# A change to a kernel

A Trainium2 kernel in raw Bass. Each change is traced through the code before it is run; then its result is given, and at the end why.

## The inputs

From the reference program:

~~~python
D_MODEL = 1024
BATCH = 1
SEQ = 128
DEPTH = 2
DEC_BATCH = 1
DEC_SEQ = 512
PAST_LEN = 128
GRID_W = 64
EPS = 1e-6
HG_HEADS = 8
HG_DK = 64
HG_DV = 64
HG_CHUNK = 32
FORGET_FLOOR = 1e-6
MLA_HEADS = 8
MLA_Q_LORA = 384
MLA_KV_LORA = 256
MLA_NOPE = 64
MLA_ROPE = 32
MLA_V = 64
MLA_SCALE = (MLA_NOPE + MLA_ROPE) ** -0.5
ROPE_AXIS_DIM = MLA_ROPE // 2
ROPE_BASE = 10000.0
Q_BLOCK = 128
MIX_WIDTH = HG_HEADS * HG_DV + MLA_HEADS * MLA_V
IN_WIDTHS = (HG_HEADS * HG_DK, HG_HEADS * HG_DK, HG_HEADS * HG_DK, HG_HEADS * HG_DV, HG_HEADS * HG_DV, MLA_Q_LORA, MLA_KV_LORA, MLA_ROPE)
IN_WIDTH = 3 * HG_HEADS * HG_DK + 2 * HG_HEADS * HG_DV + MLA_Q_LORA + MLA_KV_LORA + MLA_ROPE
PEER_HEADS = 8
PEER_NKEYS = 128
PEER_EXPERTS = PEER_NKEYS * PEER_NKEYS
PEER_DQ = 256
PEER_TOPK = 16
TOK_BLOCK = 128
kernel_name = 'hymba_hgrn2_mla_peer_diffusion_step'
~~~

The reference program's inputs, by name, type and shape:

~~~text
x_prompt: float32 [1, 128, 1024]
x_sample: float32 [1, 512, 1024]
cache_ckv: float32 [1, 2, 128, 256]
cache_kpe: float32 [1, 2, 128, 32]
state_hgrn: float32 [1, 2, 2, 8, 64, 64]
c: float32 [1, 1024]
c_ctx: float32 [1024]
w_ada: float32 [2, 1024, 6144]
b_ada: float32 [2, 6144]
norm_mix: float32 [2, 1024]
w_in: float32 [2, 1024, 3232]
hgrn_lb_logits: float32 [2, 2, 512]
hgrn_norm: float32 [2, 64]
mla_q_norm: float32 [2, 384]
mla_wqb: float32 [2, 384, 768]
mla_kv_norm: float32 [2, 256]
mla_wkvb: float32 [2, 256, 1024]
w_out: float32 [2, 1024, 1024]
norm_ffn: float32 [2, 1024]
peer_wq: float32 [2, 1024, 2048]
peer_keys: float32 [2, 2, 8, 128, 128]
peer_u: float32 [2, 16384, 1024]
peer_v: float32 [2, 16384, 1024]
final_norm: float32 [1024]
~~~

## The kernel

This version passes the check below. Parts that the changes do not touch are left out, as marked.

~~~python
from contextlib import ExitStack
import numpy as np
import concourse.bass as bass
from concourse import mybir
ALU = mybir.AluOpType
ACT = mybir.ActivationFunctionType
AX = mybir.AxisListType
F32 = mybir.dt.float32
I32 = mybir.dt.int32
U32 = mybir.dt.uint32
U8 = mybir.dt.uint8
P = 128
D = 1024
KC = D // P
# ... lines 15 to 19 left out
PASSES = [(g, l) for l in range(DEPTH) for g in range(2)]
NT = [TILES[g] for g, _ in PASSES]
U0 = [sum(NT[:p]) for p in range(4)]
NU = sum(NT)
H, DK = 8, 64
QL, KVL, ROPE, DQ = 384, 256, 32, 96
SCALE = float(64 + 32) ** -0.5
NK, TOPK = 128, 16
EXPERTS = NK * NK
N_IN, N_OUT, N_WQ = 26, 8, 16
N_ADA, SECT = 48, 8
WR = 3
# ... lines 32 to 38 stand in the diff
NG = P // WG
WCH = 2
HB = P // 2
NCU = H * TOPK // CU
NCV = H * TOPK // CV
# ... lines 44 to 56 left out
def modulations(l, lo, hi):
    out = []
    for j in range(lo, hi):
        out.append((("ada", l, j), 1.5))
        if j % (3 * SECT) == 2 * SECT - 1:
            out.append((("adafin", l, j // (3 * SECT)), 1))
    return out
def norms(p, b):
    out = []
    for t in range(*BATCHES[p][b]):
        out += [(("rms", p, t, 0), 4), (("norm", p, t, 0), 4)]
    return out
def projections(p, b, lo=0, hi=N_IN):
    t0, t1 = BATCHES[p][b]
    out = [(("inp", p, b, j), 2 * max(1, (t1 - t0) * 0.9)) for j in range(lo, hi)]
    if hi == N_IN:
        out.append((("fgate", p, b), 4))
        out += [(("small", p), 0)] if b == 0 else []
        out += [(("rows", p), 0), (("latn", p), 3 + 3 * NT[p])] if b == len(BATCHES[p]) - 1 else []
    return out
def late_projections(p):
    tiles = [(("inc", p, j, t), 2.2) for j in range(LATE, N_IN) for t in range(NT[p])]
    return tiles, [(("small", p), 0), (("rows", p), 0), (("latn", p), 15)]
def scans(p, t0, t1):
    return [(("hg", p, t, m), 4) for t in range(t0, t1) for m in range(LV)]
def keys_values(p):
    nt, g = NT[p], PASSES[p][0]
    out = [(("wb", p), 0), (("stores", p), 0)] if p else []
    if g:
        out += [(("hgS", p), 5)] + [(("hgo", p, t), 2) for t in range(nt)]
    return out + [(("latT", p), 3 * nt), (("kn", p), 20 if g else 6), (("va", p), 9 if g else 2)]
def outputs(p):
    return [(("hgfin", p, t), 4) for t in range(NT[p])]
def attention(p, t):
    out = [(("q", p, t), 8), (("sc", p, t, 0), 2), (("sc", p, t, 1), 2), (("pt", p, t, 0), 2)]
    for hh in range(H):
        if hh + 2 < H:
            out.append((("sc", p, t, hh + 2), 2))
        out.append((("pv", p, t, hh), 1))
        if hh + 1 < H:
            out.append((("pt", p, t, hh + 1), 2))
    return out
def served(p, t):
    return (t, t + 1) if (p, t) in SHARED else (t,)
def joined(p, t):
    tiles = served(p, t)
    return [(("outp", p, t, i), 5 * len(tiles)) for i in range(N_OUT // WCH)] \
        + [step for a in tiles for step in ((("rms", p, a, 1), 4), (("norm", p, a, 1), 6))]
# ... lines 105 to 112 left out
def opened(p):
    steps, heads = searched(p, 0), choice(p, 0)
    half = N_WQ // WCH // 2
    first, second, scores = steps[:half], steps[half:2 * half], steps[2 * half:]
    return joined(p, 0) + first + scores[:1] + heads[:1] + second[:2] + heads[1:2] + second[2:] + scores[1:]
def spread(a, b, until=1.0):
    def placed(steps):
        total, at, out = sum(us for _, us in steps), 0.0, []
        for step, us in steps:
            out.append(((at + us / 2) / total, step))
            at += us
        return out
    merged = sorted([(x, 0, i, step) for i, (x, step) in enumerate(placed(a))]
                  + [(x * until, 1, i, step) for i, (x, step) in enumerate(placed(b))])
    return [step for _, _, _, step in merged]
def spread_pairs(a, b):
    return [(step, 3) for step in spread(a, b)]
def chosen_and_read(p, t, beside):
    u = U0[p] + t
    heads = choice(p, t)
    share = TOPK // CU
    out = []
    for hh in range(2, H):
        out += [(("u", u, c), 2.6) for c in range((hh - 2) * share, (hh - 1) * share)] + [heads[hh]]
    return spread(out + [heads[H]], beside), [(("u", u, c), 1) for c in range((H - 2) * share, NCU)]
def plan():
    def alone(steps):
        return [step for step, _ in steps]
# ... lines 141 to 153 stand in the diff
    ahead = {1: spread_pairs(attention(1, 0), outputs(1)) + [(("keys", 1), 0)] + opened(1)}
    prompt_q = queries(2, 0)
    beside_u = {0: [(("fgate", 1, 0), 4)] + spread_pairs(scans(1, 0, 1), late[:cut]), 1: searched(1, 1)[:-2],
                2: spread_pairs(attention(1, 3), modulations(1, N_ADA // 2, N_ADA)) + queries(1, 2),
                3: keys_values(2) + spread_pairs(attention(2, 0), outputs(2)) + [(("keys", 1), 0), (("score", 1, 3, 0), 3), (("score", 1, 3, 1), 3)],
                4: norms(3, 0) + projections(3, 0),
                5: norms(3, 1) + projections(3, 1) + scans(3, 3, 4) + keys_values(3)[:6],
                6: searched(3, 1)[:-2], 7: attention(3, 3) + joined(3, 2)}
    last = scans(1, 3, 4)
    beside_v = {0: spread_pairs(scans(1, 1, 3), late[cut:]) + last[:3] + latents + last[3:] + keys_values(1),
                1: queries(1, 1)[-2:] + spread_pairs(choice(1, 1), spread_pairs(modulations(1, 0, N_ADA // 2), attention(1, 2))),
                2: spread_pairs(choice(1, 2), norms(2, 0) + projections(2, 0, 0, 20)) + projections(2, 0, 20)
                + scans(2, 0, 1),
                3: [(("keys", 2), 0)] + spread_pairs(choice(1, 3), prompt_q[:-2]) + prompt_q[-2:] + choice(2, 0),
                4: scans(3, 0, 3),
                5: keys_values(3)[6:] + spread_pairs(attention(3, 0), outputs(3)) + [(("keys", 3), 0)] + opened(3),
                6: queries(3, 1)[-2:] + spread_pairs(choice(3, 1), attention(3, 2)), 7: searched(3, 2) + choice(3, 2),
# ... lines 171 to 173 left out
    for u in range(NU):
        out += alone(ahead.get(u, []))
        rest = [(("u", u, c), 1) for c in range(NCU)]
        if u in entry:
            steps, rest = chosen_and_read(*entry[u])
# ... lines 179 to 181 left out
        out += spread(rest, beside_u.get(u, []), dense.get(u, 1.0))
        out.append(("gelu", u))
        out += spread([(("v", u, c), 1) for c in range(NCV)], beside_v[u], dense.get(u, 1.0))
        out.append(("fin", u))
    return out + [("y", NU - 1)]
PLAN = plan()
# ... lines 188 to 192 left out
def raises(step):
    name, a = step[0], step[1:]
    if name == "ada":
        pieces = int(a[1] % SECT > 0) + int(a[1] % SECT == SECT - 1)
# ... lines 197 to 199 left out
    if name == "norm":
        n = 4 if a[2] else 2
        return {"tp": n, "te": n}
    if name == "rms":
        return {"ms": 1, "rt": 1, "xn": 1}
    if name in ("inp", "inc"):
# ... lines 206 to 214 left out
    if name == "fgate":
# ... lines 216 to 270 left out
    for step in PLAN + [("end",)]:
# ... lines 272 to 276 left out
PLACE = {step: k for k, step in enumerate(PLAN)}
def before(k, name):
    return TALLY[k].get(name, 0)
def after(step, name):
    return TALLY[PLACE[step] + 1].get(name, 0)
def weight_tiles():
    out = []
    for k, step in enumerate(PLAN):
        name, a = step[0], step[1:]
        it, wu = before(k, "it"), before(k, "wu")
# ... lines 287 to 302 left out
        for i, (array, index) in enumerate(srcs):
            last = raises(step).get("it", 0) if name in ("outp", "wq") else 1
            if name == "inc":
                last = after(("inc", a[0], a[1], NT[a[0]] - 1), "it") - it
# ... lines 307 to 311 left out
    for k, step in enumerate(PLAN):
        if step[0] in ("u", "v"):
# ... lines 314 to 319 left out
EARLY = sum(k < PLACE["score", 0, 0, 0] for _, _, _, k in WEIGHTS)
def weight_slots():
    slots, turns, olds, last, count = [], [], [], {}, {}
    for n in range(len(WEIGHTS)):
        slot = n % WE if n < EARLY else n % WR
# ... lines 325 to 332 left out
def gather_slots():
    slots, turns, olds, last, count = [], [], [], {}, {}
    for n, (u, _, _, _) in enumerate(GATHERS):
        slot = n % GF if u == 0 else n % GR
# ... lines 337 to 346 left out
def build(nc, A, O):
    with ExitStack() as ctx:
        def sb(name, shape, dt=F32):
            return ctx.enter_context(nc.sbuf_tensor(name, shape, dt))
# ... lines 351 to 354 left out
        x = sb("x", [P, 5, D])
        gate = sb("gate", [P, D // 2])
# ... lines 357 to 363 left out
        wqb = sb("wqb", [P, 3, H * DQ])
# ... lines 365 to 367 left out
        sigq = U[:, 0:6144].rearrange("p (a t) -> p a t", t=DEC)
        Kt = U[:, 6144:7168].rearrange("p (d g t) -> p d g t", d=2, t=P)
        wqbf = wqb[:, :, :].rearrange("p a b -> p (a b)")
        Asb = hflat[:, 3072:4096].rearrange("p (a t) -> p a t", t=P)
        hT1 = hflat[:, 2048:3072].rearrange("p (c t) -> p c t", t=P)
# ... lines 373 to 380 stand in the diff
        o = sb("o", [P, 4, 512])
        lat = sb("lat", [P, 2976])
        cq = lat[:, 0:1536].rearrange("p (t n) -> p t n", n=QL)
        ckv = lat[:, 1536:2816].rearrange("p (t n) -> p t n", n=KVL)
# ... lines 385 to 389 left out
        PT1 = hflat[:, 1536:2816].rearrange("p (b a t) -> p b a t", b=2, t=P)
        idxf = lat[:, 2816:2944]
        xn = sb("xn", [P, D])
        rt = xn[:, 0:256].rearrange("p (i n) -> p i n", i=4)
# ... lines 394 to 401 stand in the diff
        mT0 = wqbf[:, 0:1024].rearrange("p (c t) -> p c t", t=P)
        cqT0 = ring[:, GR - 1, 0:QL].rearrange("p (c t) -> p c t", t=P)
# ... lines 404 to 410 stand in the diff
        S = sb("S", [P, 2, 4, DK])
        ident = sb("ident", [P, P])
        mk = sb("mk", [P, 6, HB], U8)
        one = sb("one", [P, 1])
# ... lines 415 to 420 left out
        bada = sb("bada", [P, DEPTH, N_ADA])
        nrm = sb("nrm", [P, DEPTH, 2, KC])
        mods = sb("mods", [P, DEPTH, N_ADA, 2])
# ... lines 424 to 427 left out
        hrow = sb("hrow", [P, DEPTH, DK])
        frow = U[:, 0:D]
        yt = U[:, D:3 * D].rearrange("p (b d) -> p b d", b=2)
# ... lines 431 to 436 left out
        ri = sb("ri", [P, H])
# ... lines 438 to 454 left out
        acc = ps("acc", [P, D])
        tb = ps("tb", [P, 2, 512])
# ... lines 457 to 465 left out
        s_w = [sem(f"s_w{i}") for i in range(WE)]
# ... lines 467 to 473 left out
        s_g = [sem(f"s_g{i}") for i in range(GR)]
        c_dve = sem("c_dve")
        C = {name: sem("s_" + name) for name in (
            "it",
            "ia",
            "id",
            "tp",
            "te",
# ... lines 482 to 516 left out
        rest = [(staged.rearrange("p (d m t) -> p d m t", d=2, t=HB), A["masks"]), (x[:, 1:5, :], A["x"][:, 1:5, :]),
# ... lines 518 to 538 left out
        def turned_queries(p):
            return QT if p else QT0
# ... lines 541 to 558 left out
        def state_in(p, t, d, nt):
            first = t == 0 if d == 0 else t == nt - 1
# ... lines 561 to 564 left out
        def _(sp):
# ... lines 566 to 568 left out
            for k, step in enumerate(PLAN):
# ... lines 570 to 586 left out
                elif name == "small":
                    p, = a
                    g, l = PASSES[p]
                    if g:
                        sp.wait_ge(C["it"], after(("score", p - 1, NT[p - 1] - 1, 1), "it"))
                        sp.wait_ge(C["tk"], U0[p])
                        sp.wait_ge(C["tp"], after(("soft", U0[p] - 1), "tp"))
# ... lines 594 to 596 left out
                elif name == "rows":
                    p, = a
                    if p:
                        sp.wait_ge(C["it"], after(("inc", p, N_IN - 1, NT[p] - 1) if p == 1 else
# ... lines 601 to 604 left out
                elif name == "wb":
                    p, = a
                    g, l = PASSES[p]
                    if p:
                        sp.wait_ge(C["it"], after(("hg", p, NT[p] - 1, LV - 1), "it"))
                    sp.dma_start(wkvb[:, :, :], A["wkvb"][l]).then_inc(s_wb, 16)
                    sp.dma_start(wqb[:, :, :], A["wqb"][l]).then_inc(s_wb, 16)
                elif name == "stores":
                    p, = a
                    g, l = PASSES[p]
                    if not g:
                        sp.wait_ge(C["ia"], after(("hg", p, 0, LV - 1), "ia"))
                        sp.dma_start(O["state"][l], products_home(p)[1][:, :, 0, :].rearrange("p d (g n) -> p d g n", n=DK))\
                            .then_inc(s_Sst, 16)
                        sp.wait_ge(C["cn"], after(("latn", p), "cn"))
                        sp.dma_start(O["ckv"][l], ckv[:, 0, :]).then_inc(s_out, 16)
                        sp.dma_start(O["kpe"][l], kpe[:, 0, :]).then_inc(s_out, 16)
                elif name == "keys":
                    last = max(i for i in range(k) if PLAN[i][0] in ("va", "score"))
                    sp.wait_ge(C["it"], before(last + 1, "it"))
                    sp.dma_start(keysT, A["keys"][PASSES[a[0]][1]]).then_inc(s_keys, 16)
                elif name == "y":
                    i = a[0] - (NU - 5)
                    if i == 0:
                        sp.wait_ge(C["it"], after(("sc", 3, NT[3] - 1, H - 1), "it"))
# ... lines 630 to 638 left out
        def _(pool):
            pool.iota(iota16[:, :], [[1, TOPK]], base=0, channel_multiplier=0,
                      allow_small_or_imprecise_dtypes=True).then_inc(s_const, 16)
            for n, (u, col, table, _) in enumerate(GATHERS):
                if table == "peer_u":
                    rows = eidx[:, u % 3, col:col + 1]
                    if col % TOPK == 0:
                        pool.wait_ge(C["eh"], H * u + col // TOPK + 1)
                else:
                    rows = eidxT[:, u % 3, token(col):token(col) + 1]
                    if col == 0:
                        pool.wait_ge(C["te"], after(("soft", u), "te"))
                if n == 0:
                    pool.wait_ge(C["it"], after(("score", 0, 0, 0), "it"))
# ... lines 653 to 656 left out
                elif u:
                    pool.wait_ge(C["it"], after(("hgo", 1, NT[1] - 1), "it"))
                pool.indirect_dma_start(ring[:, G_SLOT[n], :], None, A[table],
                                        bass.IndirectOffsetOnAxis(ap=rows, axis=0),
                                        ).then_inc(s_g[G_SLOT[n]], 16)
        def landed(eng, table, u, col):
            n = GATHER_AT[table, u, col]
            eng.wait_ge(s_g[G_SLOT[n]], 16 * G_TURN[n])
            return ring[:, G_SLOT[n], :]
        @block.tensor
        def _(pe):
# ... lines 668 to 670 left out
            items, banks = [], []
# ... lines 672 to 677 left out
            def pair(by):
                n = len(items)
                if n >= 2:
                    pe.wait_ge(C[items[n - 2][0]], items[n - 2][1])
                freed[by] += 1
                items.append((by, freed[by]))
# ... lines 684 to 691 left out
            def transposes(pieces):
                b = bank("te")
                for i, piece in enumerate(pieces):
                    m = piece.shape[1]
                    ins = nc.tensor.transpose(tb[0:m, b, i * P:(i + 1) * P], piece, ident[:, :])
                ins.then_inc(C["tp"], 1)
            def copied():
                pe.wait_ge(C["te"], freed["te"])
            def gate_row(which, g, l):
                b = pair("ia")
                pe.wait_ge(C["id"], after(("ada", l, (3 * which + 3) * SECT - 1), "id"))
# ... lines 703 to 707 left out
            def norm(k, p, t, which):
                pe.wait_ge(C["xn"], before(k, "xn"))
                for i in range(2):
                    transposes([xn[:, (4 * i + c) * P:(4 * i + c + 1) * P] for c in range(4)])
                if which:
                    copied()
                    for i in range(2):
# ... lines 715 to 721 stand in the diff
                h = normed_in(p, b)
                if j < 12:
                    n = (t1 - t0) * P
                    for c in range(KC):
                        ins = nc.tensor.matmul(out[:, 0:n], wt[:, c, :], h[:, c, 0:n],
                                               start=(c == 0), stop=(c == KC - 1))
                else:
                    m = P if j < N_IN - 1 else ROPE
# ... lines 730 to 734 left out
            def project_late(k, p, j, t):
# ... lines 736 to 739 left out
                m = P if j < N_IN - 1 else ROPE
# ... lines 741 to 744 left out
            def recurrence(k, p, t, m):
                lv = before(PLACE["hg", p, t, 0], "lv")
                cols = slice(t * P, (t + 1) * P)
                rows = [slice(0, 64), slice(64, 128)]
# ... lines 749 to 751 left out
                if m == 0:
                    pe.wait_ge(C["hk"], before(k, "hk") + int(not same_batch(p, t - 1, t)))
                    out = pair("id")
                    for gg in range(4):
                        for d in range(2):
                            for e, r in enumerate(rows):
# ... lines 758 to 763 left out
                if m < LV - 1:
# ... lines 765 to 767 left out
                    for gg in range(4):
                        for e, r in enumerate(rows):
# ... lines 770 to 776 left out
                pe.wait_ge(C["id"], after(("hg", p, t, MERGED), "id"))
                pe.wait_ge(C["ia"], after(("hg", p, t, LV - 2), "ia"))
                for hh in range(H):
                    gg, e = hh // 2, hh % 2
                    ins = nc.tensor.matmul(out[:, hh * DK:(hh + 1) * DK], gated[:, 4 * e + gg, :],
                                           V[:, t, hh * DK:(hh + 1) * DK], start=True, stop=True)
# ... lines 783 to 787 left out
                for d in range(2):
                    for gg in range(4):
                        for e in range(2):
                            hh = 2 * gg + e
                            at = 512 + 256 * d + gg * DK
                            ins = nc.tensor.matmul(out[64 * e:64 * e + 64, at:at + DK], KTn[:, d, gg, 64 * e:64 * e + 64],
                                                   V[:, t, hh * DK:(hh + 1) * DK], start=True, stop=True)
                ins.then_inc(C["it"], 1)
            def from_state(k, p, t):
# ... lines 797 to 799 left out
                for hh in range(H):
                    gg, e = hh // 2, hh % 2
                    r = slice(64 * e, 64 * e + 64)
                    for d in range(2):
                        ins = nc.tensor.matmul(out[:, 512 * e + gg * DK:512 * e + (gg + 1) * DK],
# ... lines 805 to 807 left out
            def latents_T(k, p):
                g = PASSES[p][0]
                pe.wait_ge(C["cn"], after(("latn", p), "cn"))
# ... lines 811 to 816 left out
            def keys_T(k, p):
                keys = (NT[p] + PASSES[p][0]) * P
                keyed = latents_home(p)[1]
                pe.wait_ge(s_wb, 32 * (p + 1))
                for hh in range(H):
                    b = pair("ia")
                    for k0 in range(0, keys, 512):
                        kn = min(512, keys - k0)
                        for c in range(2):
                            ins = nc.tensor.matmul(b[0:64, k0:k0 + kn], wkvb[:, c, hh * P:hh * P + 64],
                                                   keyed[:, c, k0:k0 + kn], start=(c == 0), stop=(c == 1))
# ... lines 828 to 838 left out
            def queries(k, p, t):
# ... lines 840 to 848 left out
                for i in range(2):
                    transposes([qn[:, (4 * i + c) * DQ:(4 * i + c + 1) * DQ] for c in range(4)])
                copied()
            def scores(k, p, t, hh):
                keys = (NT[p] + PASSES[p][0]) * P
# ... lines 854 to 860 stand in the diff
                kt_n = NT[p] + PASSES[p][0]
                rows = probabilities(p, t)[0][:, hh % 2, :]
                pe.wait_ge(C["ia"], after(("sc", p, t, hh), "ia"))
                transposes([rows[:, a * P:(a + 1) * P] for a in range(min(4, kt_n))])
                if kt_n > 4:
                    transposes([rows[:, 4 * P:5 * P]])
            def head(k, p, t, hh):
                kt_n = NT[p] + PASSES[p][0]
                b = bank("td")
# ... lines 870 to 876 stand in the diff
                tiles = served(p, t)
                if i * WCH % 8 == 0:
                    open_pair = [pair(by) for _ in tiles]
                for j in range(i * WCH, (i + 1) * WCH):
                    wt = wtile()
                    for a, out in zip(tiles, open_pair):
# ... lines 883 to 886 left out
                        elif a == tiles[-1]:
                            ins.then_inc(C["wu"], 1)
            def output(k, p, t, i):
                if i == 0:
                    g, l = PASSES[p]
                    gate_row(0, g, l)
                    pe.wait_ge(C["hg"], before(k, "hg"))
# ... lines 894 to 900 stand in the diff
            def peer_queries(k, p, t, i):
                project_chunk(p, t, i, "ia", lambda out, w, m, c: nc.tensor.matmul(
                    out, w, m, start=(c == 0), stop=(c == KC - 1)))
            def sub_key_scores(k, p, t, i):
# ... lines 905 to 911 left out
            def modulation(k, l, j):
# ... lines 913 to 924 left out
                if j % SECT:
                    pe.wait_ge(C["ia"], done - 1)
                    columns(j - 1)
                if j % SECT == SECT - 1:
                    pe.wait_ge(C["ia"], done)
                    columns(j)
            def sum_v(k, u, c):
# ... lines 932 to 936 left out
                rows = [landed(pe, "peer_v", u, col) for col in cols]
                for half in range(2):
                    for col, row in zip(cols, rows):
# ... lines 940 to 958 left out
            do = {"norm": norm, "inp": project, "inc": project_late, "hg": recurrence, "hgo": from_state, "latT": latents_T, "kn": keys_T,
# ... lines 960 to 965 left out
        def _(act):
# ... lines 967 to 969 left out
            def got_pair(n):
                act.wait_ge(C["it"], n + 1)
                return pp[:, n % 2, :]
            def copy(dst, src, **kw):
                return nc.scalar.activation(dst, src, ACT.Copy, **kw)
# ... lines 975 to 979 left out
            def norm(k, p, t, which):
                g, l = PASSES[p]
                if t == 0:
                    act.wait_ge(C["mods"], after(("adafin", l, which), "mods"))
# ... lines 984 to 1027 left out
            def project_late(k, p, j, t):
# ... lines 1029 to 1032 left out
                elif j < 23:
                    ins = copy(cq[:, t, (j - 20) * P:(j - 19) * P], src[:, 0:P])
                elif j < 25:
                    ins = copy(ckv[:, g + t, (j - 23) * P:(j - 22) * P], src[:, 0:P])
                else:
                    ins = copy(kpe[:, g + t, :], src[:, 0:ROPE])
                ins.then_inc(C["ia"], 1)
            def modulation(k, l, j):
                copy(part_home(l)[:, j % 2, :], got_pair(before(k, "it"))[:, 0:P]).then_inc(C["ia"], 1)
            def start_tile(k, p, t):
# ... lines 1043 to 1049 left out
                for d in range(2):
                    copy(Pt[:, 1 - d], f[d])
# ... lines 1052 to 1054 left out
            def recurrence(k, p, t, m):
# ... lines 1056 to 1058 left out
                elif m == LV - 1:
# ... lines 1060 to 1062 left out
                    for d in range(2):
                        copy(KTn[:, d], got_t(n + d)).then_inc(C["te"], 1)
                    src = got_pair(before(k, "it"))
                    copy(o[:, t, :], src[:, 0:512])
                    copy(carried[:, :, t, :], src[:, 512:1024].rearrange("p (d n) -> p d n", d=2)).then_inc(C["ia"], 1)
                elif m > MERGED:
                    c = LEVELS[m - 1]
                    src = got_pair(before(k, "it")).rearrange("p (e m) -> p e m", e=2)[:, :, 0:4 * HB]\
                        .rearrange("p e (g t) -> p e g t", t=HB)
                    to = gated[:, :, :].rearrange("p (e g) t -> p e g t", e=2)
                    if c < HB:
                        act.wait_ge(C["id"], after(("hg", p, t, MERGED), "id"))
                        for i in range(P // c):
                            j = c * (i + 1 - 2 * (i % 2)) % HB
                            ins = copy(to[c * i:c * i + c, :, :, j:j + c], src[c * i:c * i + c, :, :, j:j + c])
                    else:
                        act.wait_ge(C["ia"], after(("hg", p, t, m - 1), "ia"))
                        copy(gated[HB:P, :, HB:P], gated[HB:P, :, 0:HB]).then_inc(C["mv"], 1)
                        copy(to[0:HB, :, :, HB:P], src[0:HB])
                        act.wait_ge(C["mv"], before(k, "mv") + 1)
                        ins = copy(to[HB:P, :, :, 0:HB], src[HB:P])
# ... lines 1084 to 1088 left out
            def latents_T(k, p):
# ... lines 1090 to 1092 left out
                turned_q, turned_kv = latents_home(p)
                for t in range(NT[p]):
                    copy(turned_q[:, :, t * P:(t + 1) * P], got_t(n)[:, 0:3, :]).then_inc(C["te"], 1)
                    n += 1
                for t in range(NT[p] + PASSES[p][0]):
# ... lines 1098 to 1112 stand in the diff
                    .then_inc(C["ia"], 1)
                for i in range(2):
                    copy(turned_queries(p)[0:DQ, 4 * i:4 * i + 4, :], got_t(before(k, "tp") + i)[0:DQ, :, :]).then_inc(C["te"], 1)
            def scores(k, p, t, hh):
                keys = (NT[p] + PASSES[p][0]) * P
                b = got_pair(before(k, "it"))
# ... lines 1119 to 1124 left out
                nc.scalar.activation(probabilities(p, t)[0][:, hh % 2, 0:keys], b[:, 0:keys], ACT.Exp, scale=SCALE, bias=nb[:, hh % 2, :],
                                     accum_out=es[:, hh:hh + 1]).then_inc(C["ia"], 1)
            def turned(k, p, t, hh):
                kt_n = NT[p] + PASSES[p][0]
                n = before(k, "tp")
                a = min(4, kt_n)
                cols = probabilities(p, t)[1][:, hh % 2]
                if hh >= 2:
                    act.wait_ge(C["tp"], after(("pv", p, t, hh - 2), "tp"))
                copy(cols[:, 0:a, :], got_t(n)[:, 0:a, :]).then_inc(C["te"], 1)
                if kt_n > 4:
                    copy(cols[:, 4, :], got_t(n + 1)[:, 0, :]).then_inc(C["te"], 1)
            def output(k, p, t, step):
# ... lines 1138 to 1140 left out
                for a in served(p, t):
                    for i in range(2):
                        copy(normed_home(p, a)[:, 4 * i:4 * i + 4, :], got_t(n)).then_inc(C["te"], 1)
# ... lines 1144 to 1147 left out
                copy(xn[:, :], got_pair(before(k, "it"))).then_inc(C["ia"], 1)
            def peer_queries(k, p, t, step):
# ... lines 1150 to 1153 left out
                for n, a in enumerate(served(p, t)):
                    b = got_pair(before(k, "it") + n)
                    copy(query_home(p, a, i), b.rearrange("p (a t) -> p a t", t=P)).then_inc(C["ia"], 1)
            def sub_key_scores(k, p, t, i):
                if t:
                    act.wait_ge(C["eh"], after(("soft", U0[p] + t - 1), "eh"))
                if p == 0:
                    act.wait_ge(s_out, 32)
                b = got_pair(before(k, "it"))
                copy(SS[:, 8 * i:8 * i + 8, :], b.rearrange("p (a k) -> p a k", k=NK)).then_inc(C["ia"], 1)
            def normed_rows(k, u):
                p = max(q for q in range(4) if U0[q] <= u)
                act.wait_ge(C["te"], after(("norm", p, u - U0[p], 1), "te"))
                for half, freed in enumerate(("xh", "xr")):
# ... lines 1168 to 1170 left out
                    copy(acc[:, cols], h2[:, u % 2, cols]).then_inc(C["hp"], 1)
            def soft(k, u):
# ... lines 1173 to 1177 left out
                copy(eidxT[:, u % 3, :], src[:, 0, :]).then_inc(C["te"], 1)
            def gelu(k, u):
                act.wait_ge(C["dot"], u + 1)
                nc.scalar.activation(gl[:, :], dot[:, :], ACT.Gelu).then_inc(C["gl"], 1)
                copy(wvT[:, :], got_t(before(k, "tp"))[:, 0, :]).then_inc(C["te"], 1)
# ... lines 1183 to 1185 left out
            def place(u, group):
# ... lines 1187 to 1192 left out
                copy(dst, src).then_inc(C["wz"], 1)
# ... lines 1194 to 1196 left out
            def finish(k, u):
# ... lines 1198 to 1200 left out
                copy(gate[:, :], b[:, 0:512]).then_inc(C["ra"], 1)
                act.wait_ge(C["rb"], u + 1)
                copy(gate[:, :], b[:, 512:1024]).then_inc(C["ia"], 1)
# ... lines 1204 to 1219 left out
        def _(dve):
# ... lines 1221 to 1229 left out
            def rms(k, src, junk, s, n):
# ... lines 1231 to 1234 left out
            def normed(k, p, t, which):
# ... lines 1236 to 1238 left out
                if p == 1 and t == 0 and not which:
                    dve.wait_ge(s_rest, 16 * len(rest))
                if before(k, "tp"):
                    dve.wait_ge(C["tp"], before(k, "tp"))
                if not which and t == BATCHES[p][-1][0] > 0:
                    dve.wait_ge(C["it"], after(("hg", p, t - 1, LV - 1), "it"))
# ... lines 1245 to 1259 left out
            def recurrence(k, p, t, step):
                first = PLACE["hg", p, t, 0]
# ... lines 1262 to 1275 left out
                def operands(m):
                    c = LEVELS[m - 1]
                    if m >= 3:
                        dve.wait_ge(C["it"], after(("hg", p, t, m - 2), "it"))
                    elif before(first, "o"):
                        dve.wait_ge(C["it"], before(first, "it") - 2 + m)
# ... lines 1282 to 1289 left out
                def through():
                    dve.wait_ge(C["it"], after(("hg", p, t, LV - 3), "it"))
# ... lines 1292 to 1323 left out
            def states(k, p):
# ... lines 1325 to 1327 left out
                dve.wait_ge(C["ia"], after(("hg", p, nt - 1, LV - 1), "ia"))
                tmp = xn[:, 0:512].rearrange("p (d g n) -> p d g n", d=2, n=DK)
                for i in range(nt - 1):
                    tb_ = nt - 1 - i
                    old = S[:, :, :, :] if i == 0 else both(state_in(p, i, 0, nt), state_in(p, tb_, 1, nt))
                    new = both(carried[:, 0, i], carried[:, 1, tb_]).rearrange("p d (g n) -> p d g n", n=DK)
                    decay = both(Dt[:, 0, i], Dt[:, 1, tb_]).unsqueeze(3).to_broadcast([P, 2, 4, DK])
# ... lines 1335 to 1340 left out
            def from_state(k, p, t):
# ... lines 1342 to 1344 left out
                dst = o[:, t, :].rearrange("p (g e n) -> p e g n", e=2, n=DK)
                v.tensor_tensor(dst, src.rearrange("p e (g n) -> p e g n", n=DK), dst, ALU.add).then_inc(C["id"], 1)
                dve.wait_ge(C["id"], before(k, "id") + 1)
            def out_norm(k, p, t):
# ... lines 1349 to 1351 left out
                if t == 0:
                    dve.wait_ge(C["ia"], after(("hg", p, NT[p] - 1, LV - 1), "ia"))
                ov = o[:, t, :].rearrange("p (h n) -> p h n", n=DK)
                sq = cand[:, :, :].rearrange("p a b -> p (a b)").rearrange("p (h n) -> p h n", n=DK)
                link(v.tensor_tensor(sq, ov, ov, ALU.mult))
                link(v.tensor_reduce(st8[:, 0, :], sq, AX.X, ALU.add))
                v.tensor_scalar(st8[:, 1, :], st8[:, 0, :], 1.0 / DK, EPS, ALU.mult, ALU.add).then_inc(C["ms"], 1)
                dve.wait_ge(C["rt"], before(k, "rt") + 1)
                link(v.reciprocal(st8[:, 3, :], st8[:, 2, :]))
                link(v.tensor_tensor(ov, ov, st8[:, 3, :].unsqueeze(2).to_broadcast([P, H, DK]), ALU.mult))
                link(v.tensor_tensor(ov, ov, hrow[:, l, :].unsqueeze(1).to_broadcast([P, H, DK]), ALU.mult))
# ... lines 1363 to 1368 left out
                v.tensor_tensor(tmp[2], x1, sin, ALU.mult)
                link(v.tensor_tensor(tmp[3], x2, cos, ALU.mult))
                v.tensor_tensor(x1, tmp[0], tmp[1], ALU.subtract)
                return v.tensor_tensor(x2, tmp[2], tmp[3], ALU.add)
            def latents(k, p):
                g, nt = PASSES[p][0], NT[p]
                dve.wait_ge(s_sw, 16 * n_small(p))
                dve.wait_ge(s_row, 32 * (p + 1))
                if p == 1:
                    dve.wait_ge(C["ia"], after(("inc", p, N_IN - 1, NT[p] - 1), "ia"))
                qrow, kvrow = gain_rows(p)
                link(v.memset(st8[:, 1, :], 1.0))
                for t in range(nt):
                    link(v.tensor_tensor_reduce(xn[:, 0:QL], cq[:, t, :], cq[:, t, :], 1.0 / QL, EPS, ALU.mult, ALU.add,
                                                st8[:, 1, t:t + 1]))
                    ins = v.tensor_tensor_reduce(xn[:, 0:KVL], ckv[:, g + t, :], ckv[:, g + t, :], 1.0 / KVL, EPS,
# ... lines 1385 to 1403 left out
            def queries(k, p, t):
# ... lines 1405 to 1408 left out
                qv = qn.rearrange("p (h n) -> p h n", n=DQ)
                for ax in range(2):
                    vec = qv[:, :, 64 + 16 * ax:80 + 16 * ax].rearrange("p h (two n) -> p h two n", two=2)
                    cs = [rope[:, i, t, 8 * ax:8 * ax + 8].unsqueeze(1).to_broadcast([P, H, 8]) for i in range(2)]
# ... lines 1413 to 1416 left out
            def scores(k, p, t, hh):
                keys = (NT[p] + PASSES[p][0]) * P
                n = before(k, "it")
                dve.wait_ge(C["it"], n + 1)
                if hh >= 2:
                    dve.wait_ge(C["ia"], after(("sc", p, t, hh - 2), "ia"))
                link(v.tensor_reduce(mx[:, hh % 2, :], pp[:, n % 2, 0:keys], AX.X, ALU.max))
                v.tensor_scalar(nb[:, hh % 2, :], mx[:, hh % 2, :], -SCALE, None, ALU.mult).then_inc(C["mx"], 1)
            def head(k, p, t, hh):
                n = before(k, "tp")
# ... lines 1427 to 1433 stand in the diff
                if step == 0:
                    dve.wait_ge(C["ia"], before(k, "ia") + 1)
                if step < N_OUT // WCH - 1:
                    return
# ... lines 1438 to 1442 left out
                    v.tensor_tensor(x[:, g + a, :], x[:, g + a, :], prod, ALU.add).then_inc(C["id"], 1)
                    dve.wait_ge(C["id"], before(k, "id") + i + 1)
            def topk(k, u, hh):
                l = 0 if u < U0[2] else 1
                p = max(q for q in range(4) if U0[q] <= u)
                if hh in (0, H // 2):
                    dve.wait_ge(C["ia"], after(("score", p, u - U0[p], 2 * hh // H), "ia"))
# ... lines 1450 to 1455 left out
                high = [mark(v.max(v16[:, s, lo], src[s])) for s in range(2)]
                for s in range(2):
                    dve.wait_ge(c_dve, high[s])
                    v.max_index(i16[:, s, lo], v16[:, s, lo], src[s])
                cut = [mark(v.match_replace(left[s], v16[:, s, lo], src[s], -3.0e38)) for s in range(2)]
                low = []
                for s in range(2):
                    dve.wait_ge(c_dve, cut[s])
                    low.append(mark(v.max(v16[:, s, hi], left[s])))
                for s in range(2):
                    dve.wait_ge(c_dve, low[s])
                    found = mark(v.max_index(i16[:, s, hi], v16[:, s, hi], left[s]))
                cv = cand[:, 0, :].rearrange("p (a b) -> p a b", b=TOPK)
                grid = mark(v.tensor_tensor(cv, v16[:, 0, :].unsqueeze(2).to_broadcast([P, TOPK, TOPK]),
                                            v16[:, 1, :].unsqueeze(1).to_broadcast([P, TOPK, TOPK]), ALU.add))
# ... lines 1471 to 1484 left out
                link(v.tensor_tensor(hot, abf[:, :, :].rearrange("p s k -> p k s").unsqueeze(3).to_broadcast(shape),
                                     iota16[:, :].unsqueeze(1).unsqueeze(1).to_broadcast(shape), ALU.is_equal))
                link(v.tensor_tensor(hot, hot, i16f[:, :, :].unsqueeze(1).to_broadcast(shape), ALU.mult))
# ... lines 1488 to 1490 left out
            def soft(k, u):
                v.tensor_copy(idxf, eidx[:, u % 3, :]).then_inc(C["ix"], 1)
                link(v.tensor_copy(gs[:, 0, :], bs[:, :, 0]))
                v.tensor_tensor(bs[:, :, :], bs[:, :, :], gs[:, 0, :].unsqueeze(2).to_broadcast([P, H, TOPK]),
# ... lines 1495 to 1498 left out
                link(v.tensor_tensor(gw[:, u % 3, :, :], gw[:, u % 3, :, :],
                                     gs[:, 1, :].unsqueeze(2).to_broadcast([P, H, TOPK]), ALU.mult))
            def dots(k, u, c):
                if c == 0:
                    dve.wait_ge(C["hp"], 2 * (u + 1))
                for i in range(CU):
                    rows = landed(dve, "peer_u", u, c * CU + i)
# ... lines 1506 to 1578 left out
def kernel(**inputs):
# ... lines 1580 to 1582 left out
    def tiles(w, n):
        return np.ascontiguousarray(w.reshape(DEPTH, KC, P, n, P).transpose(0, 3, 2, 1, 4))
    def rows(a):
# ... lines 1586 to 1623 left out
    A = {k: nc.dram_tensor(f"in_{k}", v.shape, mybir.dt.from_np(v.dtype), kind="ExternalInput").ap()
# ... lines 1625 to 1631 left out
~~~

## The check

Each version is built for the chip and then run in the instruction-level simulator with its race detector on. The run must end, and the outputs must be finite and agree with the reference within bounds. A version can fail by a data race, a semaphore race, a deadlock, NaN or inf, wrong values, a read of memory that it has not written, or a refusal by the build. The simulator fills memory that was never written with NaN and refuses most reads of bytes that still belong to an earlier tile.

## Change 1, to the kernel above

~~~diff
--- before.py
+++ after.py
@@ -32,7 +32,7 @@
 GR = 10
 GF = 8
 LATE = 16
-WE = 8
+WE = 7
 CU = 2
 CV = 2
 WG = 16
@@ -141,13 +141,15 @@
     first = modulations(0, 0, 2 * SECT)
     rms, norm = norms(0, 0)
     inputs = projections(0, 0)
-    out = alone(first[:4] + [(("x0",), 0)] + first[4:12] + [rms] + first[12:] + [norm] + inputs[:6]
-                + [(("rest",), 0)] + inputs[6:12] + [(("wb", 0), 0)])
-    out += spread(inputs[12:N_IN], norms(1, 0)) + alone(inputs[N_IN:])
-    out += spread(scans(0, 0, 1), modulations(0, 2 * SECT, 3 * SECT))
-    out += spread(keys_values(0) + [(("keys", 0), 0)] + spread_pairs(attention(0, 0), outputs(0)),
-                  modulations(0, 3 * SECT, N_ADA))
-    out += alone([(("stores", 0), 0)] + opened(0))
+    tiles, (fgate, small, rows, latn) = inputs[:N_IN], inputs[N_IN:]
+    low, high = tiles[20:], tiles[:20]
+    mla = keys_values(0)
+    heads = attention(0, 0)
+    out = alone(first[:4] + [(("x0",), 0)] + first[4:12] + [rms] + first[12:] + [norm] + low[:3] + [(("wb", 0), 0)] + low[3:]
+                + [small, rows] + high[:2] + [(("rest",), 0)])
+    out += spread(high[2:], [latn] + mla + heads[:1] + norms(1, 0)) + [fgate[0]]
+    out += spread(spread_pairs(scans(0, 0, 1), heads[1:]) + outputs(0), modulations(0, 2 * SECT, N_ADA))
+    out += alone([(("keys", 0), 0), (("stores", 0), 0)] + opened(0))
     late, latents = late_projections(1)
     cut = len(late) * 3 // 10
     entry = {0: (0, 0, projections(1, 0, 0, LATE)), 1: (1, 0, attention(1, 1) + joined(1, 1)), 6: (3, 0, attention(3, 1) + joined(3, 1))}
@@ -373,8 +375,13 @@
         Uc = hflat[:, 0:2048].rearrange("p (d t n) -> p d t n", d=2, t=4)
         kT = U[:, 0:5120].rearrange("p (h k) -> p h k", h=H)
         vatt = U[:, 5120:7680].rearrange("p (a n) -> p a n", n=512)
+        def keys_home(p):
+            return kT if p else kT0
+        def values_home(p):
+            return vatt if p else vatt0
+        def heads_home(p):
+            return V if p else att0
         V = sb("V", [P, 4, 512])
-        att = V
         GT = sb("GT", [P, 4, 512])
         qpT = GT[:, :, :].rearrange("p a b -> p (a b)").rearrange("p (a t) -> p a t", t=P)
         QT = hflat[:, 3072:4096].rearrange("p (a t) -> p a t", t=P)
@@ -394,8 +401,12 @@
         qn = xn[:, 256:1024]
         KTn = xn[:, :].rearrange("p (d g t) -> p d g t", d=2, t=P)
         ring = sb("ring", [P, GR, D])
+        h2 = sb("h2", [P, 2, D])
         hT0 = ring[:, GR - 3, :].rearrange("p (c t) -> p c t", t=P)
         QT0 = ring[:, GR - 4, :].rearrange("p (a t) -> p a t", t=P)
+        kT0 = ring[:, GR - 6, :].rearrange("p (h k) -> p h k", h=H)
+        vatt0 = h2[:, 0, 512:1024].unsqueeze(1)
+        att0 = V[:, 3:4, :]
         Asb0 = ring[:, GR - 5, :].rearrange("p (a t) -> p a t", t=P)
         Uc0 = ring[:, GR - 2, 512:1024].rearrange("p (d t n) -> p d t n", d=2, t=1)
         part0 = ring[:, GR - 1, QL + KVL:QL + KVL + 256].rearrange("p (b n) -> p b n", b=2)
@@ -404,7 +415,6 @@
         ckvT0 = ring[:, GR - 1, QL:QL + KVL].rearrange("p (c t) -> p c t", t=P)
         P0 = ring[:, GR - 2, 0:256].rearrange("p (b k) -> p b k", b=2)
         PT0 = ring[:, GR - 2, 256:512].rearrange("p (b a t) -> p b a t", b=2, t=P)
-        h2 = sb("h2", [P, 2, D])
         staged = h2[:, 0, 0:6 * HB].bitcast(I32)
         wz = sb("wz", [P, 2 * 32 * WG + 32])
         wvT = sb("wvT", [P, P])
@@ -715,7 +725,7 @@
                         transposes([normed_home(p, t)[:, 4 * i + c, :] for c in range(4)])
             def project(k, p, b, j):
                 t0, t1 = BATCHES[p][b]
-                if j == 0:
+                if k == min(place for step, place in PLACE.items() if step[:3] == ("inp", p, b)):
                     copied()
                 wt = wtile()
                 out = pair("ia")
@@ -854,7 +864,7 @@
                 b = pair("ia")
                 for k0 in range(0, keys, 512):
                     kn = min(512, keys - k0)
-                    ins = nc.tensor.matmul(b[:, k0:k0 + kn], turned_queries(p)[0:DQ, hh, :], kT[0:DQ, hh, k0:k0 + kn],
+                    ins = nc.tensor.matmul(b[:, k0:k0 + kn], turned_queries(p)[0:DQ, hh, :], keys_home(p)[0:DQ, hh, k0:k0 + kn],
                                            start=True, stop=True)
                 ins.then_inc(C["it"], 1)
             def turned(k, p, t, hh):
@@ -870,7 +880,7 @@
                 pe.wait_ge(C["te"], after(("pt", p, t, hh), "te"))
                 for a in range(kt_n):
                     ins = nc.tensor.matmul(tb[:, b, 0:DK], probabilities(p, t)[1][:, hh % 2, a, :],
-                                           vatt[:, a, hh * DK:(hh + 1) * DK], start=(a == 0), stop=(a == kt_n - 1))
+                                           values_home(p)[:, a, hh * DK:(hh + 1) * DK], start=(a == 0), stop=(a == kt_n - 1))
                 ins.then_inc(C["tp"], 1)
             def project_chunk(p, t, i, by, product):
                 nonlocal open_pair
@@ -894,7 +904,7 @@
                     pe.wait_ge(C["td"], freed["td"])
                     for a in served(p, t):
                         transposes([o[:, a, c * P:(c + 1) * P] for c in range(4)])
-                        transposes([att[:, a, c * P:(c + 1) * P] for c in range(4)])
+                        transposes([heads_home(p)[:, a, c * P:(c + 1) * P] for c in range(4)])
                     copied()
                 project_chunk(p, t, i, "id", lambda out, w, m, c: nc.tensor.matmul(
                     out, m, w, start=(c == 0), stop=(c == KC - 1)))
@@ -1098,15 +1108,15 @@
                     src = got_t(n)
                     n += 1
                     copy(turned_kv[:, :, t * P:(t + 1) * P], src[:, 0:2, :])
-                    copy(kT[64:96, :, t * P:(t + 1) * P],
+                    copy(keys_home(p)[64:96, :, t * P:(t + 1) * P],
                          src[0:ROPE, 2:3, :].to_broadcast([ROPE, H, P])).then_inc(C["te"], 1)
             def keys_T(k, p):
                 keys = (NT[p] + PASSES[p][0]) * P
                 for hh in range(H):
-                    copy(kT[0:64, hh, 0:keys], got_pair(before(k, "it") + hh)[0:64, 0:keys]).then_inc(C["ia"], 1)
+                    copy(keys_home(p)[0:64, hh, 0:keys], got_pair(before(k, "it") + hh)[0:64, 0:keys]).then_inc(C["ia"], 1)
             def values(k, p):
                 for t in range(NT[p] + PASSES[p][0]):
-                    copy(vatt[:, t, :], got_pair(before(k, "it") + t)[:, 0:512]).then_inc(C["ia"], 1)
+                    copy(values_home(p)[:, t, :], got_pair(before(k, "it") + t)[:, 0:512]).then_inc(C["ia"], 1)
             def queries(k, p, t):
                 b = got_pair(before(k, "it"))
                 copy(qn.rearrange("p (a n) -> p a n", a=2), b.rearrange("p (a n) -> p a n", a=2)[:, :, 0:QL])\
@@ -1427,7 +1437,7 @@
                 dve.wait_ge(C["ia"], after(("sc", p, t, hh), "ia"))
                 link(v.reciprocal(ri[:, hh:hh + 1], es[:, hh:hh + 1]))
                 dve.wait_ge(C["tp"], n + 1)
-                v.tensor_scalar(att[:, t, hh * DK:(hh + 1) * DK], tb[:, n % 2, 0:DK], ri[:, hh:hh + 1], None,
+                v.tensor_scalar(heads_home(p)[:, t, hh * DK:(hh + 1) * DK], tb[:, n % 2, 0:DK], ri[:, hh:hh + 1], None,
                                 ALU.mult).then_inc(C["td"], 1)
             def output(k, p, t, step):
                 g = PASSES[p][0]
~~~

### Trace

1. The diff, hunk by hunk.
- `WE` goes from 8 to 7: early weight slots and the `s_w` semaphores.
- `plan()`: for pass 0 the input tiles 20..25 come first, then `small`, `rows`, tiles 0..19, with `latn`, `latT`, `kn`, `va`, `q` and `norms(1,0)` spread beside tiles 2..19. `fgate` follows, then the scan beside the heads. `keys` and `stores` come last.
- Homes: `keys_home`, `values_home`, `heads_home`; `att` goes.
- `kT0` = ring slot 4, `vatt0` = `h2[:,0,512:1024]`, `att0` = `V[:,3:4,:]`; `h2` is declared earlier at the same size.
- `project`: the `copied()` wait moves from `j == 0` to the first placed tile of the batch.
- `scores`, `head`, output transposes, `latents_T`, `keys_T`, `values` and the DVE `head` use the new homes.

2. Does the tuple unpacking fit? `projections(0,0)` has `hi == N_IN`; pass 0 has one tile, and `t1 - t0` is 1, so it appends `fgate`, `small`, `rows`, `latn`: four after 26 tiles. `(fgate, small, rows, latn) = inputs[N_IN:]` matches. `fgate[0]` is the bare step, appended to a list of bare steps. `modulations(0,16,48)` covers what 16..24 and 24..48 covered. Closed.

3. Is the first-tile test right? For pass 0 the first placed `inp` is j = 20, and `step[:3] == ("inp", p, b)` finds its place, so PE waits for the copied `hT0` there. For the other batches the minimum is still j = 0. Closed by `if k == min(...)`.

4. Shapes of the homes. `kT0` is 1024 floats viewed as [P, 8, 128]; pass 0 has 128 keys, so `[0:DQ, hh, 0:128]` fits. `vatt0` is [P,1,512] and `a` is only 0. `att0` is [P,1,512], indexed by t = 0. All are fp32 SBUF, read by PE and written by ACT or DVE, which is legal. Nothing grows.

5. Does ring slot 4 collide? The other pass 0 users are slots 5 (`Asb0`), 6 (`QT0`), 7 (`hT0`), 8 (`P0`, `PT0`, `Uc0`) and 9 (`cqT0`, `ckvT0`, `part0`). Eight early weight slots less `WR = 3` is five, seven less three is four, which would leave slot 4 free; the line mapping a weight slot to the ring is left out. Gathers for u = 0 use slots 0..7, but the first waits `C["it"]` after `score(0,0,0)`, later in PE order than every `sc` that reads `kT0`. Nothing found here.

6. Does `vatt0` collide? `staged` is `h2[:,0,0:384]`, so columns 512..1023 are disjoint. The ordinary writes of `h2` belong to the second norm, after `outp`. Whether the junk argument of `rms` uses `h2` is in left-out lines. No fault shown.

7. Does `att0` collide with the scan? In pass 0 the scan reads `V[:, t, ...]` with t = 0, columns of tile 0; `att0` is tile 3. Pass 1 first refills V from ACT copies that follow an `it` later in PE order than the transposes of `att0`. Closed.

8. Is `xn` kept whole? `latn` uses `xn` as junk, `q` uses `qn` in it, and each `rms` fills it for its `norm`. All of them lie in the second list of one `spread`, which preserves order; the first list holds only `inp`. So nothing else that uses `xn` falls between an `rms` and its `norm`, and `rms` waits `C["tp"]` up to `before(k, "tp")`, past the `qn` transposes. Closed.

9. `keys`: `last` is now the place of `va` in pass 0, before the scan, where earlier it followed the scan. The wait therefore no longer covers the scan. Where `keysT` lies is in left-out lines, so this cannot be decided.

10. What orders `latn` behind the projections it reads? The DVE lines are
`dve.wait_ge(s_sw, 16 * n_small(p))`
`dve.wait_ge(s_row, 32 * (p + 1))`
`if p == 1: dve.wait_ge(C["ia"], after(("inc", p, N_IN - 1, NT[p] - 1), "ia"))`
and then `tensor_tensor_reduce(xn[:, 0:QL], cq[:, t, :], ...)` and the same for `ckv[:, g + t, :]`. With p = 0 the third wait is not emitted.

11. Who writes `cq` and `ckv`? The projection takes its bank by `pair("ia")`, the ACT count that frees a pair, and the printed late form has ACT copy tiles 20..22 to `cq`, 23..24 to `ckv`, 25 to `kpe`, ending in `.then_inc(C["ia"], 1)`. The body of the ordinary form is left out, but the `ia` release puts the same copy on ACT. This ACT write read by DVE needs a wait that covers it, such as one on `ia`.

12. Do the two DMA semaphores imply it? For `small` the `it`, `tk` and `tp` waits stand under `if g:`, and g is 0. For `rows` the `C["it"]` wait stands under `if p:`. SP may pass both steps as soon as the preceding weight loads have been issued; a weight load needs only its slot freed, which is seven weights back. So `s_sw` and `s_row` can be full while tiles 20..25 are still in the array or not yet copied. Even tile 25's `it` count would not show that tile's ACT copy.

13. Did something else order it before? In the old plan the tail was `alone(inputs[N_IN:])`: `fgate`, `small`, `rows`, `latn`. DVE is an in-order queue, so a wait on the last `ia` made inside `fgate` held for `latn` too. The explicit wait exists only for pass 1, the one pass whose `fgate` (beside u = 0) precedes its late tiles. That fits exactly: passes 0, 2 and 3 rely on `fgate`. The body of `fgate` is left out, but no printed line of `latents` supplies the order.

14. What stands ahead of `latn` on DVE now? `rms` of (0,0) and the modulation finishes, all before tile 20 in the plan. `fgate` is after the whole `spread`. `latn` has weight 6 at the head of its list, so it lands among tiles 2 and following. The first later DVE waits (for `norms(1,0)`) come after the reads. Could the norm's wait cover it? It makes no `C["tp"]` wait: nothing before its own place, which precedes tile 20, raises `tp`. So no visible edge joins ACT's copies into `cq`/`ckv` to the DVE reads.

15. The consequence. The pair of accesses is unordered on every schedule, whichever engine arrives first. If DVE is early, it would read unwritten `lat` as well; but the missing order itself is what the detector looks for, and it holds even when ACT happens to be early. The Trainium skill's architecture page states that engines run in parallel, synchronise only by semaphores, and that unsynchronised access to one memory is a real hazard.

16. Later steps: `stores` waits `cn` after `latn` and `ia` after the scan, which remains sound. `latT` waits `cn`, so it is ordered behind `latn` but inherits its early read.

17. Weighing. First is the unordered read of `cq` and `ckv` by `latn` in pass 0, because the `fgate` that carried the `ia` wait now follows it and `if p == 1` excludes pass 0. Next, only possible, are an unwritten read from the same place and the weakened `keys` wait. The remaining doubt is a DVE wait in left-out lines. The forecast is a data race on the `lat` tile.

Verdict before the run: it fails with a data race (chance of passing: 17 in 100).

### Result

The version read memory that it had not written, or went out of bounds.

~~~text
RuntimeError: Attempt to read data for sbuf tensor lat (id: 16) accessed memory that's uninitialized
~~~

## Trying a fix

Step 10 already has the fault, and steps 11 to 14 show the missing edge. The message names `lat (id: 16)`, which holds `cq` and `ckv`: DVE's `latn` read it uninitialized. The repair must supply pass 0's `ia` wait. `norms(1, 0)`, whose `s_rest` wait preceded `latn`, moved too; that order returns.

~~~diff
--- before.py
+++ after.py
@@ -1385,4 +1385,7 @@
                 dve.wait_ge(s_sw, 16 * n_small(p))
                 dve.wait_ge(s_row, 32 * (p + 1))
+                if p == 0:
+                    dve.wait_ge(s_rest, 16 * len(rest))
+                    dve.wait_ge(C["ia"], after(("inp", p, 0, N_IN - 1), "ia"))
                 if p == 1:
                     dve.wait_ge(C["ia"], after(("inc", p, N_IN - 1, NT[p] - 1), "ia"))
~~~

Tile 25 is the last of the low tiles, so its `ia` count covers ACT's copies into `cq`, `ckv` and `kpe`, and through PE order the transposes that read `xn`. Both awaited events stand before `latn` in the plan, so no cycle is visible, and no space is added. The remaining risk is a second fault that the first one hid, in the early `rows` load, the weaker `keys` wait or the new homes, whose other users are partly left out. Chance of passing: 68 in 100.

The patched version passed the check.

The run confirms that the two added waits together remove the unwritten read of `lat`; no run was made on a chip. The `C["ia"]` wait cures the fault. The `s_rest` wait is more order than is shown to be needed: no printed line of `latents` is shown to read what `rest` loads, so it guesses at left-out lines. It gives up the overlap of `latn` with that load.

## Why change 1 failed

The deciding rule is the simulator's: a DVE read, like this one, of bytes that nothing has written is refused. Before the change `fgate` stood ahead of `latn` on DVE's in-order queue, after all 26 tiles; its wait, not printed, likely protected these lines.

The same gap is open on a chip: the Trainium skill's architecture page states that engines run in parallel and meet only through semaphores, so DVE could normalise stale bytes.

The trace in hindsight. Steps 10 to 14 reached the cause; step 15 and the weighing chose the wrong symptom. Step 15 wrote "If DVE is early, it would read unwritten `lat` as well; but the missing order itself is what the detector looks for", and step 17 ranked the unwritten read "only possible". That assumed, without checking, that the race report would come first. The printed order pointed the other way: pass 0 is the first use of `cq` and `ckv`, the check refuses such an unwritten read, and nothing printed holds DVE for the copies while tiles 20 to 25 still need weight loads, matmuls and ACT copies. The exact timing was not provable from the page, but this was the likelier symptom.

Step 8 wrote "Closed" too early. It did not ask what holds the junk writes of `latn` into `xn` behind PE's transposes of `xn` in the norm of (0,0). No printed line of `latents` did so in pass 0; the added `C["ia"]` wait does, through PE order. Step 9's doubt about `keys` rests on left-out lines, and the patch does not touch the printed ones. The patched version passed the simulator with that wait as it is, which settles nothing about a chip.

To carry over. When a plan is reordered, check for each moved step, and for each step that it used to precede, whether its own waits cover what it reads and writes or an earlier step on that engine carried them. If the uncovered read is of a buffer's first fill, and nothing holds the reader while the writer still has work ahead of it, weigh the unwritten read ahead of the race report.
